# A change to a kernel

A Trainium2 kernel in Tile. Each change is traced through the code before it is run; then its result is given, and at the end why.

## The inputs

From the reference program:

~~~python
D_MODEL = 1024
BATCH = 1
SEQ = 512
DEPTH = 1
GRID_W = 64
CTX_LEN = 256
MIX_WIDTH = D_MODEL
RWKV_WIDTH = MIX_WIDTH // 2
HEAD_SIZE = 64
RWKV_HEADS = RWKV_WIDTH // HEAD_SIZE
FNET_WIDTH = MIX_WIDTH - RWKV_WIDTH
FNET_GROUPS = 8
FNET_GROUP_W = FNET_WIDTH // FNET_GROUPS
DECAY_LORA = 64
ICLR_LORA = 64
GATE_LORA = 128
N_DIR = 2
SHIFT_WIDTH = 3 * RWKV_WIDTH + N_DIR * (DECAY_LORA + ICLR_LORA + GATE_LORA)
IN_WIDTH = SHIFT_WIDTH + FNET_WIDTH
N_EXPERTS = 32
TOP_K = 4
D_FF = D_MODEL
SWIGLU_LIMIT = 7.0
SWIGLU_ALPHA = 1.702
EXPERT_BLOCK = 128
DEEPNORM_ALPHA = (2.0 * DEPTH) ** 0.25
DEEPNORM_BETA = (8.0 * DEPTH) ** -0.25
LN_EPS = 1e-5
GN_EPS = 64e-5
DEPTH_2 = 2
HEAD_DIM = 64
Q_BLOCK = 128
ROPE_THETA = 10000.0
EPS = 1e-6
NSA_HEADS = 8
NSA_KV_GROUPS = 2
NSA_CMP_LEN = 32
NSA_CMP_STRIDE = 16
NSA_CMP_HIDDEN = 128
NSA_SEL_LEN = 64
NSA_SEL_TOPK = 16
NSA_WINDOW = 512
FORCE_SCORE = 1e9
NSA_WIDTH = NSA_HEADS * HEAD_DIM
NSA_KV_WIDTH = NSA_KV_GROUPS * HEAD_DIM
def setup_inputs(seed=0):
    out = dict(first_inputs(seed))
    for name, value in second_inputs(seed + 1).items():
        if name != "x":
            out[name + "_2"] = value
    return out
def setup_inputs(seed=0):
    import zlib
    import numpy as np
    out = dict(_drawn_inputs(seed))
    spreads = {}
    factors = {'c_ctx': 2.88,
     'b_ada': 3.591,
     'w2_decay': 8.0,
     'a0': 3.39,
     'a2_iclr': 3.948,
     'r_k': 7.457,
     'k_k': 5.135,
     'k_a': 5.708,
     'gn_g': 8.0,
     'gn_b': 8.0,
     'b_fno': 8.0,
     'b_router': 8.0,
     'b1': 8.0,
     'b2': 8.0,
     'norm_g_2': 3.075,
     'mem_norm_g_2': 8.0,
     'nsa_q_norm_2': 8.0,
     'nsa_k_norm_2': 8.0,
     'cmp_pe_k_2': 8.0,
     'cmp_pe_v_2': 4.24,
     'fox_q_norm_2': 8.0,
     'fox_k_norm_2': 8.0,
     'mem_q_norm_2': 8.0,
     'mem_k_norm_2': 8.0}
    for name, (base, spread) in spreads.items():
        noise = np.random.default_rng([zlib.crc32(name.encode()), seed]).standard_normal(out[name].shape)
        drawn = base * np.exp(spread * noise) if base else spread * noise
        out[name] = __import__('jax').numpy.asarray(drawn.astype(out[name].dtype))
    for name, factor in factors.items():
        out[name] = (out[name] * factor).astype(out[name].dtype)
    return out
~~~

## The kernel

This version passes the check below. Parts that the changes do not touch are left out, as marked.

~~~python
from contextlib import ExitStack
import numpy as np
import concourse.bass as bass
import concourse.tile as tile
from concourse import mybir
from concourse.masks import make_identity
F = mybir.dt.float32
R = mybir.dt.float32r
I32 = mybir.dt.int32
AF = mybir.ActivationFunctionType
OP = mybir.AluOpType
AX = mybir.AxisListType
PSUM = bass.MemoryType.PSUM
# ... lines 14 to 18 left out
def consts1():
    T, C = 512, 64
# ... lines 21 to 56 left out
    at = [(round(x[0], 6), j, i, x[1]) if isinstance(x, tuple) else (0, j, i, x) for j, l in enumerate(lists) for i, x in enumerate(l)]
# ... lines 58 to 66 left out
        def f():
            if j == 0:
                loads[0]()
            if j + 1 < len(loads):
                loads[j + 1]()
            parts[j]()
        return f
    return [step(j) for j in range(len(parts))]
class Blk1:
    def __init__(self, tc, ins, ctx, ident, ones, ps, dram):
        self.tc, self.nc, self.i, self.ps, self.dram = tc, tc.nc, ins, ps, dram
        self.ident, self.ones, self.ctx = ident, ones, ctx
        self.c = ctx.enter_context(tc.tile_pool(name="f1c", bufs=1, side="right"))
    def psum(self, name="ps"):
        return self.ps.tile([128, 512], F, name=name, tag="ps", bufs=self.nps)
# ... lines 82 to 84 left out
    def params(self, tmp):
        nc, I, c = self.nc, self.i, self.c
# ... lines 87 to 106 left out
        nc.tensor.transpose(p[:, :108], rows, self.ident[:108, :108])
# ... lines 108 to 124 left out
    def mod_in(self, tmp):
        nc, I = self.nc, self.i
# ... lines 127 to 134 left out
        nc.tensor.transpose(p[:, :16], cr, self.ident[:16, :16])
        self.cc = self.c.tile([128, 8, 2], F, name="ccol")
        nc.vector.tensor_copy(self.cc, p[:, :16].rearrange("p (a k) -> p k a", a=2))
    def mod_first(self, wr, pool):
        nc, I, c = self.nc, self.i, self.c
# ... lines 140 to 144 left out
            def f():
                w = wr.tile([128, 2, 512], F, name="wada")
                nc.sync.dma_start(w, wa[k * 128:(k + 1) * 128, h * 1024:h * 1024 + 1024].rearrange("p (a n) -> p a n", n=512))
                for a in range(2):
                    q = h * 2 + a
                    nc.tensor.matmul(ps[q][32 * q:32 * q + 2], self.cc[:, k, :], w[:, a, :], start=(k == 0), stop=(k == 7), tile_position=(0, 32 * q))
            return f
        def last():
# ... lines 153 to 156 left out
            for r in range(4):
                nc.tensor.transpose(p[:, r * 128:(r + 1) * 128], mr[:, r * 128:(r + 1) * 128], self.ident)
# ... lines 159 to 168 left out
    def mod_rest(self, pool):
        nc, I = self.nc, self.i
        wa = I["w_ada"][0]
        self.modD = self.dram.tile([6, 1024], F, name="modR")
        acc, raw = {}, {}
        def load(q):
            def f():
                h, k = q // 8, q % 8
                w = raw[q] = pool.tile([128, 1024], F, name="mraw", tag="mraw", bufs=2)
                nc.sync.dma_start(w, wa[k * 128:(k + 1) * 128, 2048 + h * 1024:3072 + h * 1024])
# ... lines 179 to 212 left out
    def memory(self, pool):
        nc, I = self.nc, self.i
        M = {}
        self.memD = self.dram.tile([128, 8, 256], F, name="memD")
# ... lines 217 to 219 left out
            M["T"] = pool.tile([128, 8, 256], F, name="memT")
# ... lines 221 to 227 left out
        def turn(t, k0):
            def f():
                p = self.psum()
                for k in range(4):
                    nc.tensor.transpose(p[:, k * 128:(k + 1) * 128], M["x"][:, t, (k0 + k) * 128:(k0 + k + 1) * 128], self.ident)
                nc.scalar.activation(M["T"][:, k0:k0 + 4, t * 128:(t + 1) * 128], p.rearrange("p (k t) -> p k t", t=128), AF.Copy)
                if (t, k0) == (1, 4):
                    nc.scalar.dma_start(self.memD, M["T"])
# ... lines 236 to 250 left out
    def front(self):
        tc, nc, I, c = self.tc, self.nc, self.i, self.c
        self.x0 = self.dram.tile([512, 1024], F, name="x0D")
        with tc.tile_pool(name="fh", bufs=1) as hp, tc.tile_pool(name="ft", bufs=1) as tmp, tc.tile_pool(name="fw", bufs=2) as wp:
            hlat = [hp.tile([128, 8, 512], R, name=f"hl{j}") for j in "hl"]
            early = ExitStack()
            e1 = early.enter_context(tc.tile_pool(name="fe", bufs=1))
            hctx = [e1.tile([128, 8, 256], R, name=f"hc{j}") for j in "hl"]
            with tc.tile_pool(name="fx", bufs=1) as xp, tc.tile_pool(name="fwa", bufs=4) as wr:
# ... lines 260 to 270 left out
                for t, src in zip(gb, (I["ln0_g"], I["ln0_b"])):
                    nc.scalar.dma_start(t[0:1], src.rearrange("(a n) -> a n", a=1))
                for t in gb:
                    for a in range(2):
                        p, cs = self.psum(), slice(a * 512, (a + 1) * 512)
# ... lines 276 to 281 left out
                def turn(t):
                    def f():
                        nc.vector.tensor_scalar(xs[t], xs[t], mv[:, t, 0:1], mv[:, t, 1:2], op0=OP.subtract, op1=OP.mult)
                        for k0 in (0, 4):
                            p = self.psum()
                            for k in range(4):
                                nc.tensor.transpose(p[:, k * 128:(k + 1) * 128], xs[t][:, (k0 + k) * 128:(k0 + k + 1) * 128], self.ident)
# ... lines 289 to 297 left out
                for k in range(8):
                    for a, (s, (hh, hl)) in enumerate(((slice(0, 512), hlat), (slice(512, 768), hctx))):
# ... lines 300 to 339 left out
            def group(c0, n, ctx, evac):
                def load(j):
                    def f():
                        cs = slice(c0 + j * 128, c0 + j * 128 + 128)
                        raw = raws[c0, j] = wp.tile([128, 8, 128], F, name="wraw")
                        nc.sync.dma_start(raw, w[:, cs].rearrange("(k p) n -> p k n", p=128))
# ... lines 346 to 386 left out
            self.kD, self.knD, self.vD = [self.dram.tile([128, 6, 4, 2, 128], F, name=n) for n in ("kD", "knD", "vD")]
            self.rD = self.dram.tile([128, 4, 4, 2, 128], F, name="rD")
            self.gdD = self.dram.tile([128, 2, 512], F, name="gdD")
            self.fD = self.dram.tile([128, 4, 512], F, name="fD")
# ... lines 391 to 402 left out
                def f(j, pl, pq):
                    t = tmp.tile([128, 768], F, name="vt", tag="vt", bufs=3)
                    shift(pl, pq, ch + j, t[:, 256:768], t[:, 0:256] if ctx else None)
                    spill(dst, j, t)
# ... lines 407 to 414 left out
            def ev_f(j, pl, pq):
                t = tmp.tile([128, 512], F, name="fe", tag="sh1", bufs=2)
# ... lines 417 to 436 left out
    def norm_keys(self, pool, spill):
        nc = self.nc
        ss = pool.tile([128, 4, 768], F, name="kn")
        for hp in range(4):
            nc.scalar.activation(ss[:, hp], self.k[:, hp], AF.Square, scale=self.col("kk", hp))
            for s in (slice(0, 512), slice(512, 768)):
# ... lines 443 to 449 left out
            nc.vector.scalar_tensor_tensor(ss[:, hp], self.k[:, hp], self.col("kk", hp), ss[:, hp], op0=OP.mult, op1=OP.mult)
            spill(self.knD, hp, ss[:, hp])
    def open_wkv(self):
        tc, nc, I = self.tc, self.nc, self.i
        self.yD = [self.dram.tile([512, 512], F, name=f"yD{d}") for d in range(2)]
        self.prD = self.dram.tile([128, 4, 4, 2, 128], F, name="prD")
        self.vtD = [self.dram.tile([512, 512], F, name=f"vtD{d}") for d in range(2)]
        self.gnD = [[self.dram.tile([128, 512], F, name=f"gnD{d}{u}") for u in range(2, 5)] for d in range(2)]
        wc = self.wA = self.ctx.enter_context(tc.tile_pool(name="wA", bufs=1, side="right", reuse_waits="tile"))
# ... lines 459 to 464 stand in the diff
    def get(self, u, k):
        return self.U[u][k] if u < 6 else []
    def head(self):
        g = self.get
        return spread(g(0, "a1"), HD[0], HD[1]) + spread(g(0, "a2"), HD[2], HD[3]) + spread(g(0, "s"), HD[4], HD[5]) + spread(g(1, "a1"), HD[6], HD[7])
    def wkv(self):
        tc, nc = self.tc, self.nc
        get = self.get
        self.xa.append(self.keep(tc.tile_pool(name="xa1", bufs=1, reuse_waits="tile")))
        with tc.tile_pool(name="wB", bufs=1, reuse_waits="tile") as wc, tc.tile_pool(name="wx", bufs=2, reuse_waits="tile") as wx:
            self.wB, self.wx = wc, wx
            self.xa.append(wc)
            self.fd += [wc.tile([128, 4, 4, 64], F, name=f"fd{a}") for a in (1, 2)]
            self.xb = [wc.tile([128, 4, 128], F, name=f"xb{a}") for a in range(2)]
            for t in self.fd[1:] + self.xb:
# ... lines 480 to 489 left out
            play(*ls)
    def tt(self, name):
        return self.ttile([128, 4, 4, 64], name)
    def ttile(self, shape, name):
        j = self.ntt % (self.nt[0] + self.nt[1])
        self.ntt += 1
        if self.wB is None or j < self.nt[0]:
            return self.wA.tile(shape, F, name=name, tag="t", bufs=self.nt[0])
# ... lines 498 to 504 stand in the diff
        S = {"u": u}
        def load():
            for nm, src, on in (("k", self.kD, True), ("kn", self.knD, True), ("r", self.rD, lat)):
                if on:
                    S[nm] = self.tt(nm)
                    nc.sync.dma_start(S[nm].rearrange("p h n t -> p (h n t)"), src[:, u - (6 - src.shape[1])].rearrange("p h d t -> p (h d t)"))
        def lora(i):
            def f():
                w, src, nm = ((self.w2[0], self.lw, "sw"), (self.w2[1], self.la, "a"))[i]
                dst = S[nm] = self.tt(nm)
                for d in range(2):
                    hd = slice(d * 64, d * 64 + 64)
                    c0 = u * 128
                    cs = slice(c0, c0 + 128)
                    if d == 1:
                        c0 = 255 - c0 if u < 2 else 767 + 256 - c0
                        cs = slice(c0, c0 - 128 if c0 >= 128 else None, -1)
# ... lines 522 to 524 left out
                    for hp in range(4):
                        nc.scalar.activation(dst[:, hp, 2 * d:2 * d + 2, :].rearrange("p n t -> p (n t)"), p[:, hp * 128:(hp + 1) * 128], AF.Tanh,
                                             bias=self.hb[:, i * 8 + d * 4 + hp:i * 8 + d * 4 + hp + 1], scale=0.5)
                nc.scalar.activation(dst, dst, AF.Copy, bias=0.5, scale=0.5)
            return f
        def expo1():
            sw = S["sw"]
            c = S["c"] = self.tt("cum")
            for hp in range(4):
# ... lines 534 to 540 stand in the diff
            nc.gpsimd.tensor_copy(pcc, e1[:, :, :, 63])
        def keys1():
            a = S["a"]
            kd = S["kd"] = self.tt("kd")
            for hp in range(4):
                nc.scalar.activation(kd[:, hp], a[:, hp], AF.Identity, scale=self.col("ka", hp), bias=self.kx[:, hp:hp + 1])
            nc.gpsimd.tensor_tensor(a, a, S["kn"], op=OP.mult)
            nc.gpsimd.tensor_tensor(kd, kd, S["k"], op=OP.mult)
        def keys2():
            bk = S["bk"] = self.wA.tile([128, 4, 4, 2, 64], F, name="bk", tag="bk", bufs=1)
            nc.vector.tensor_tensor(bk[:, :, :, 0, :], S["a"], S["e2"], op=OP.mult)
            nc.vector.tensor_tensor(bk[:, :, :, 1, :], S["kd"], S["e2"], op=OP.mult)
        def keys3():
            ar = S["ar"] = self.ubuf(u, [128, 4, 2, 4, 2, 64], "ar")
            kn = S["kn"]
            for h in range(2):
                p = slice(h * 64, h * 64 + 64)
                nc.vector.tensor_tensor(ar[p, :, h, :, 0, 1:], kn[p, :, :, 1:], S["e1"][p, :, :, :63], op=OP.mult)
                nc.gpsimd.tensor_copy(ar[p, :, h, :, 0, 0], kn[p, :, :, 0])
        def keys4():
            ar, r = S["ar"], S["r"]
            for h in range(2):
                p = slice(h * 64, h * 64 + 64)
                nc.vector.tensor_tensor(ar[p, :, h, :, 1, :], r[p], S["e1"][p], op=OP.mult)
            nc.gpsimd.tensor_tensor(S["kd"], S["kd"], r, op=OP.mult)
            nc.sync.dma_start(self.prD[:, u - 2].rearrange("p h d t -> p (h d t)"), S["kd"].rearrange("p h n t -> p (h n t)"))
        def gram(hp):
            def f():
                bk, ar = S["bk"], S["ar"]
                if hp == 0:
                    S["lm"] = self.ubuf(u, [128, 2, 4, 4, 64], "lm")
                lm = S["lm"]
                w = 2 if lat else 1
                for h in range(2):
                    p = slice(h * 64, h * 64 + 64)
                    o = slice(64 - h * 64, 128 - h * 64)
# ... lines 577 to 579 left out
                    nc.vector.tensor_tensor(lm[64:128, h, hp], pg[0:64, :, 0, :], self.msk[0:64, None, 128:192].to_broadcast([64, 4, 64]), op=OP.mult)
                    mk = self.msk[64:128, :128].rearrange("p (a t) -> p a t", t=64)[:, None, 0:w, :].to_broadcast([64, 4, w, 64])
                    nc.vector.tensor_tensor(ar[o, hp, h, :, 0:w, :], pg[64:128, :, 0:w, :], mk, op=OP.mult)
                    if lat:
                        nc.vector.tensor_tensor(lm[0:64, h, hp], pg[0:64, :, 1, :], self.msk[0:64, None, 64:128].to_broadcast([64, 4, 64]), op=OP.mult)
            return f
        def move():
            lm = S["lm"]
            scr = self.dram.tile([2, 32, 32, 32], F, name="scN", tag="scN", bufs=3)
            for b in range(2):
                nc.sync.dma_start(scr[b].rearrange("c s t -> s c t"), lm[64 + 32 * b:96 + 32 * b].rearrange("p h a n t -> p (h a n) t")[:, :, 32 * b:32 * b + 32])
            N = S["N"] = self.ttile([128, 32, 32], "N")
            for a in range(2):
                nc.sync.dma_start(N[a * 64:(a + 1) * 64], scr.rearrange("b c s t -> (b c) s t"))
        def turn():
            bk = S["bk"]
            bkt = S["bkt"] = self.xa[u % 3].tile([128, 4, 4, 128], F, name="bkt", tag=f"S{4 + u % 3}", bufs=1)
            for n in range(4):
                p = self.psum()
                for hp in range(4):
                    nc.tensor.transpose(p[:, hp * 128:(hp + 1) * 128], bk[:, hp, n].rearrange("p a t -> p (a t)"), self.ident)
                nc.scalar.activation(bkt[:, n], p.rearrange("p (h c) -> p h c", c=128), AF.Copy)
        def solve(a, b):
# ... lines 603 to 613 stand in the diff
                    nc.vector.tensor_tensor(tm[:, :m, :w], Fm[:, :m, s:s + 1].to_broadcast([128, m, w]),
# ... lines 615 to 661 stand in the diff
        return self.sv[d, k]
    def chain(self, S):
        nc, wx, u = self.nc, self.wx, S["u"]
        L = {}
        def fill(d, i):
            def f():
                if (d, i) == (0, 0):
                    L["v"] = self.tt("v")
                    nc.sync.dma_start(L["v"].rearrange("p h n t -> p (h n t)"), self.vD[:, u].rearrange("p h d t -> p (h d t)"))
                p = self.psum()
                for hp in range(4):
                    nc.tensor.transpose(p[:64, hp * 128:(hp + 1) * 128], L["v"][:, hp, 2 * d + i, :], self.ident)
                pv = p[:64].rearrange("p (a h i) -> p a h i", a=4, h=2)
                sv = self.slab(d, 2 * u + i)
                nc.scalar.activation(sv[64:128, :, 0, :], pv[:, :, 0, :], AF.Copy)
                nc.scalar.activation(sv[0:64, :, 1, :], pv[:, :, 1, :], AF.Copy)
                uv = wx.tile([128, 4, 2, 64], F, name="uv", tag=f"uv{d}", bufs=2)
                nc.scalar.activation(uv[64:128], pv, AF.Copy)
                L[d, i] = (sv, uv)
# ... lines 681 to 683 left out
                if u == 0 and i == 0:
                    nc.gpsimd.memset(sv[0:64, :, 0, :], 0.0)
                    nc.gpsimd.memset(sv[64:128, :, 1, :], 0.0)
            return f
        def X(d, i):
            def f():
                n = 2 * d + i
                sv, uv = L[d, i]
                ar = S["ar"]
                px = self.psum()
                for hp in range(4):
                    for h in range(2):
                        nc.tensor.matmul(px[h * 64:h * 64 + 64, hp * 64:hp * 64 + 64], ar[:, hp, h, n, 0, :], sv[:, hp, h, :], start=True, stop=True)
# ... lines 697 to 700 left out
                if (u, i) != (5, 1):
                    ps = L["ps", d] = wx.tile([128, 4, 64], F, name="pst", tag="pst", bufs=2)
                    for h in range(2):
                        r = slice(h * 64, h * 64 + 64)
                        nc.gpsimd.tensor_tensor(ps[r], sv[r, :, h, :], S["pc"][r, :, n:n + 1].to_broadcast([64, 4, 64]), op=OP.mult)
            return f
        def V(d, i):
            def f():
                n = 2 * d + i
                sv, uv = L[d, i]
                pu = self.psum()
                for hp in range(4):
                    nc.tensor.matmul(pu[:64, hp * 128:(hp + 1) * 128], S["fd"][:, hp, n, :], L["xb", d][:, hp, :], start=True, stop=True)
                puv = pu[:64].rearrange("p (a h i) -> p a h i", a=4, h=2)
                nc.scalar.activation(uv[0:64, 0:2], puv[:, 0:2], AF.Copy)
                nc.vector.tensor_copy(uv[0:64, 2:4], puv[:, 2:4])
            return f
        def St(d, i):
            def f():
                n = 2 * d + i
                sv, uv = L[d, i]
# ... lines 722 to 730 left out
                for h in range(2):
                    r = slice(h * 64, h * 64 + 64)
                    nc.vector.tensor_tensor(sn[r, :, h, :], t2[r], L["ps", d][r], op=OP.add)
            return f
        def Y(d, i):
            def f():
# ... lines 737 to 739 left out
                sv, uv = L[d, i]
                py = self.psum()
                for hp in range(4):
                    for h in range(2):
                        q = (hp * 2 + h) * 64
                        nc.tensor.matmul(py[:64, q:q + 64], S["ar"][:, hp, h, n, 1, :], sv[:, hp, h, :], start=True, stop=False)
                        nc.tensor.matmul(py[:64, q:q + 64], S["lm"][0:64, h, hp, n, :], uv[0:64, hp, h, :], start=False, stop=True)
# ... lines 747 to 753 left out
        nc, I = self.nc, self.i
# ... lines 755 to 771 left out
    def fourier(self):
        nc, X = self.nc, self.X
        def first():
            cw = X["cw"] = self.tt("cw").rearrange("p h a (b c) -> p h (a b c)", b=1).rearrange("p h (s e) -> p h s e", s=2)
            nc.gpsimd.memset(cw, 0.0)
            for s in range(2):
                p = self.psum()
                nc.tensor.matmul(p[:64], X["dfc"][:, s * 64:(s + 1) * 64], X["wf"], start=True, stop=True)
                pv = p[:64].rearrange("p (c a e) -> p c a e", a=2, e=64)
                for a in range(2):
                    nc.scalar.activation(cw[a * 64:(a + 1) * 64, :, s, a * 64:(a + 1) * 64], pv[:, :, a, :], AF.Copy)
            self.fo = [self.xa[a].tile([128, 4, 512], R, name="fo" + "hl"[a], tag=f"S{4 + a}", bufs=1) for a in range(2)]
        def second(t, c2):
            def f():
# ... lines 786 to 789 left out
                pv = p.rearrange("p (j s e) -> p j s e", j=2, s=2)
                if c2 == 0:
                    X["z", t] = self.ttile([128, 2, 512], "zf")
                for s in range(2):
                    nc.scalar.activation(X["z", t][:, s, c2 * 256:c2 * 256 + 256].rearrange("p (j e) -> p j e", j=2), pv[:, :, s], AF.Copy)
            return f
        def third(ch, s):
            def f():
# ... lines 798 to 802 left out
                q = slice(0, 257) if s == 0 else slice(257, 512)
# ... lines 804 to 821 left out
        nc, I, X = self.nc, self.i, self.X
# ... lines 823 to 833 left out
    def gn(self, u, room, small, done):
# ... lines 835 to 842 left out
        def load(d):
            def f():
                Z["y", d], Z["q", d], Z["v", d], Z["p", d] = room(d)
                nc.sync.dma_start(Z["y", d], self.yD[d][r0:r0 + 128, :])
                nc.sync.dma_start(Z["v", d], self.vtD[d][r0:r0 + 128, :])
                nc.sync.dma_start(Z["p", d].rearrange("p (h t) -> p h t", t=128), self.prD[:, u - 2, :, d, :])
                if d == 0:
                    Z["s"] = small.tile([128, 2, 8], F, name="gns", tag="gns", bufs=2)
            return f
        def mean(d):
            def f():
                m = Z["m", d] = small.tile([128, 8], F, name="gnm", tag="gnm", bufs=2)
                nc.vector.tensor_reduce(m, hd(Z["y", d]), axis=AX.X, op=OP.add)
                nc.vector.tensor_scalar(m, m, -1.0 / 64, None, op0=OP.mult)
                nc.gpsimd.tensor_tensor(hd(Z["y", d]), hd(Z["y", d]), bc(m), op=OP.add)
                nc.scalar.activation(Z["q", d], Z["y", d], AF.Square)
            return f
        def bonus(d):
            def f():
                p = self.psum()
                for hp in range(4):
                    nc.tensor.matmul(p[:, 0:8], Z["p", d][:, hp * 128:(hp + 1) * 128], X["rk"][:, d, hp, :], start=hp == 0, stop=hp == 3)
                b = small.tile([128, 8], F, name="gnb", tag="gnb", bufs=2)
                nc.scalar.activation(b, p[:, 0:8], AF.Copy)
                nc.gpsimd.tensor_tensor(hd(Z["v", d]), hd(Z["v", d]), bc(b), op=OP.mult)
                nc.gpsimd.tensor_tensor(Z["v", d], Z["v", d], X["gb"], op=OP.add)
            return f
        def var(d):
            def f():
                nc.vector.tensor_reduce(Z["s"][:, d], hd(Z["q", d]), axis=AX.X, op=OP.add)
                if d == 1:
                    self.rsqrt(Z["s"].rearrange("p d h -> p (d h)"), 64, 64e-5, small)
            return f
        def gate(d):
            def f():
                p = Z["g", d] = self.psum()
                nc.tensor.matmul(p, X["gd"][:, d, r0:r0 + 128], X["g2"][:, d, :], start=True, stop=True)
                y = Z["y", d]
                nc.vector.tensor_tensor(hd(y), hd(y), bc(Z["s"][:, d]), op=OP.mult)
                nc.gpsimd.tensor_tensor(y, y, X["gg"], op=OP.mult)
            return f
        def last(d):
            def f():
                y = Z["y", d]
                nc.vector.tensor_tensor(y, y, Z["v", d], op=OP.add)
                nc.vector.tensor_tensor(y, y, Z["g", d], op=OP.mult)
                done(d, y)
            return f
        return [load(0), load(1)], [s(d) for s in (mean, bonus, var, gate, last) for d in D]
    def gn_pieces(self):
        nc, X = self.nc, self.X
        big = {}
        def room(u, d):
            if u == 3:
                a, b = [self.ttile([128, 2, 512], n) for n in ("gna", "gnb")]
# ... lines 898 to 903 left out
        us = [self.gn(u, lambda d, u=u: room(u, d), self.wx, lambda d, y, u=u: nc.scalar.dma_start(self.gnD[d][u - 2], y)) for u in range(2, 5)]
# ... lines 905 to 911 left out
    def gn_end(self, pool, oh, ol, spare):
        nc, I, X = self.nc, self.i, self.X
# ... lines 914 to 919 left out
        def room(d):
# ... lines 921 to 924 left out
        loads, body = self.gn(5, room, pool, keep)
# ... lines 926 to 937 left out
        def turn(t):
            def f():
                a, b = get(0, t + 2), get(1, 5 - t)
                p = self.psum()
                for hp in range(4):
                    cs = slice(hp * 128, (hp + 1) * 128)
                    nc.tensor.matmul(p[:, cs], a[:, cs], self.ident, start=True, stop=False)
                    nc.tensor.matmul(p[:, cs], b[:, cs], rev, start=False, stop=True)
                v = p.rearrange("p (k t) -> p k t", t=128)
                ts = slice(t * 128, (t + 1) * 128)
# ... lines 948 to 951 left out
    def output(self, rw, gn, W, pool, h2, hT, setup, each):
        nc, I = self.nc, self.i
# ... lines 954 to 973 left out
        self.x1 = self.dram.tile([512, 1024], F, name="x1D")
        order = (1, 2, 0, 3)
        st = {t: pool.tile([128, 2, 6], F, name=f"ost{t}") for t in range(4)}
        def mm(p, t, kk, w, first, last):
            ts = slice(t * 128, (t + 1) * 128)
# ... lines 979 to 984 left out
        def half(t, p, c2):
            cs = slice(c2 * 512, (c2 + 1) * 512)
# ... lines 987 to 1035 left out
    def finish(self, t, xa, st, rows, pool, h2, hT):
# ... lines 1037 to 1047 left out
        for k0 in (0, 4):
            cs = slice(k0 * 128, k0 * 128 + 512)
            nc.vector.tensor_tensor(h[:, cs], xh[:, cs], rows["G"][:, cs], op=OP.mult)
            nc.vector.tensor_tensor(h[:, cs], h[:, cs], rows["B"][:, cs], op=OP.add)
        def turn():
            for k0 in (0, 4):
                p = self.psum()
                for k in range(4):
                    nc.tensor.transpose(p[:, k * 128:(k + 1) * 128], h[:, (k0 + k) * 128:(k0 + k + 1) * 128], self.ident)
# ... lines 1057 to 1075 left out
    two = []
# ... lines 1077 to 1096 left out
        self.tiles, self.n, self.split = tiles, n, split
class Weights:
# ... lines 1099 to 1113 left out
    def split(self, raw, room=None):
        nc = self.nc
        raw, n = raw
        hi, lo = room or [self.par.tile([128, self.kn, 512], R, name="w" + a) for a in ("hi", "lo")]
# ... lines 1118 to 1171 left out
class Moe:
    def __init__(self, tc, ins, ctx, ident, ones, W, ps, dram, small):
        self.tc, self.nc, self.i, self.W, self.ps, self.dram = tc, tc.nc, ins, W, ps, dram
        self.ident, self.ones = ident, ones
        E = ctx.enter_context
# ... lines 1177 to 1180 left out
    def psum(self, name="ps"):
        return self.ps.tile([128, 512], F, name=name, tag="ps", bufs=self.nps)
    def consts(self):
        nc, I, c = self.nc, self.i, self.c
# ... lines 1185 to 1204 left out
    def consts2(self, pool):
        nc, I, c = self.nc, self.i, self.c
# ... lines 1207 to 1214 left out
        for a in range(2):
            t = pool.tile([128, 1024], F, name="mb1r", tag="fxh", bufs=2)
            s = slice(a * 1024, (a + 1) * 1024)
            p = slice(a * 64, a * 64 + 32)
# ... lines 1219 to 1232 left out
    def route_first(self, ixf):
        nc, c, tt = self.nc, self.c, self.t
        T = 4
        e0 = tt.tile([128, 4, T], F, name="e0")
        nc.vector.tensor_scalar(e0, ixf, 0.0, None, op0=OP.is_equal)
        s0, b0 = tt.tile([128, T], F, name="s0"), tt.tile([128, T], F, name="b0")
# ... lines 1239 to 1266 left out
    def route(self):
        nc, c, tt = self.nc, self.c, self.t
        T, E = 4, 32
# ... lines 1270 to 1273 left out
        ixf = tt.tile([128, 4, T], F, name="ixf")
# ... lines 1275 to 1278 left out
        eq = tt.tile([128, T, E], F, name="eq")
        sel = tt.tile([128, T, E], F, name="sel")
        nc.vector.tensor_tensor(sel, oh[:, 0], oh[:, 1], op=OP.add)
        nc.vector.tensor_tensor(eq, oh[:, 2], oh[:, 3], op=OP.add)
        nc.vector.tensor_tensor(sel, sel, eq, op=OP.add)
        pc = self.psum()
        all_ = tt.tile([128, E], F, name="selall")
        nc.vector.tensor_reduce(all_, sel.rearrange("p t e -> p e t"), axis=AX.X, op=OP.add)
        nc.tensor.matmul(pc[:, :E], self.ones, all_, start=True, stop=True)
        cnt = tt.tile([128, E], F, name="cnt")
        nc.vector.tensor_copy(cnt, pc[:, :E])
        key = tt.tile([128, E], F, name="key")
        nc.vector.tensor_tensor(key, cnt, self.first, op=OP.add)
        own = tt.tile([32, 1], F, name="own")
        tmp = tt.tile([32, E], F, name="rtmp")
        tm2 = tt.tile([32, E], F, name="rtm2")
        nc.vector.tensor_tensor(tmp, key[:32], self.ident[:32, :32], op=OP.mult)
# ... lines 1296 to 1300 left out
        rank = tt.tile([32, 1], F, name="rank")
        nc.vector.tensor_reduce(rank, tmp, axis=AX.X, op=OP.add)
        perm = tt.tile([32, E], F, name="perm")
# ... lines 1304 to 1306 left out
        dr = tt.tile([32, E], F, name="drank")
        nc.vector.tensor_scalar(dr, self.ident[:32, :32], rank, None, op0=OP.mult)
        cc = tt.tile([32, 1], F, name="ccol")
# ... lines 1310 to 1319 left out
        rrow = tt.tile([128, E], F, name="rrow")
        nc.vector.tensor_copy(rrow, po[:, 2 * E:3 * E])
        ohr = c.tile([128, 4, T, E], F, name="ohr")
        rk = tt.tile([128, 4, T], F, name="rk")
        big = tt.tile([128, 4, T, E], F, name="bigt")
# ... lines 1325 to 1328 left out
        selr = tt.tile([128, T, E], F, name="selr")
# ... lines 1330 to 1333 left out
        before = tt.tile([128, T, E], F, name="selb")
# ... lines 1335 to 1348 left out
    def choice(self):
        nc, c = self.nc, self.c
        mv = self.later[1]
        T = 4
# ... lines 1353 to 1360 left out
    def gates(self):
        nc, c, x_, gt = self.nc, self.c, self.x, self.gt
        ohr = self.later[2]
        T, E = 4, 32
# ... lines 1365 to 1374 left out
    def gate_sums(self):
        nc, c, x_, gt = self.nc, self.c, self.x, self.gt
        oh = self.later[0]
        T, E = 4, 32
# ... lines 1379 to 1384 left out
        for t in range(T):
            nc.tensor.transpose(p[:E, t * 128:(t + 1) * 128], G[:, t, :], self.ident)
# ... lines 1387 to 1397 left out
    def hots(self, r0, n, start, two, posm=None):
# ... lines 1399 to 1437 left out
    def transposed(self, src, n, x, k0):
# ... lines 1439 to 1441 left out
        for k in range(n):
            nc.tensor.transpose(p[:, k * m:(k + 1) * m], src[:m, k * 128:(k + 1) * 128], self.ident[:m, :m])
# ... lines 1444 to 1523 left out
    def experts(self, hD, x1, gt2):
        nc, x_, c, I = self.nc, self.x, self.c, self.i
# ... lines 1526 to 1550 left out
        def unpack(r):
            xs[r] = []
            for x, (_, _, m) in zip(xg[r], blocks(r)):
# ... lines 1554 to 1557 left out
        def up(r, cc):
# ... lines 1559 to 1564 left out
            for k0 in range(0, 8, kn):
                w = self.W.next()
                for p, xx in zip(ps, x):
# ... lines 1568 to 1577 left out
        def down(r, cc):
# ... lines 1579 to 1583 left out
            for k0 in range(0, 8, kn):
                w = self.W.next()
                for p, a in zip(ps, acts[r]):
# ... lines 1587 to 1599 left out
            for p, yy, (b, _, m) in zip(ps, y, bl):
# ... lines 1601 to 1603 left out
            def f():
                a = self.acc[t]
                nc.gpsimd.tensor_tensor(a, a, fin["gt"], op=OP.mult)
                nc.vector.scalar_tensor_tensor(a, fin[t], ALPHA, a, op0=OP.mult, op1=OP.add)
# ... lines 1608 to 1618 left out
        def collect(ys, cc, end, ot):
# ... lines 1620 to 1624 left out
            cs = slice(cc * 512, (cc + 1) * 512)
# ... lines 1626 to 1650 left out
        at = [[] for _ in every]
        tiles, rows, unp = [], [], {0: -1}
# ... lines 1653 to 1685 left out
        for n, (g, (a, r, cc)) in enumerate(every):
# ... lines 1687 to 1706 left out
            if a == 1 and r == [q for b, q, h in order(g) if (b, h) == (1, cc)][-1]:
                ready = [(y, b) for r in g for y, (b, _, _) in zip(ys[r, cc], blocks(r))]
# ... lines 1709 to 1715 left out
        nc, c, I = self.nc, self.c, self.i
# ... lines 1717 to 1726 left out
        tc, nc, x_, c, I = self.tc, self.nc, self.x, self.c, self.i
# ... lines 1728 to 1801 left out
            def f():
                p = self.psum()
                s = slice(cc * 512, (cc + 1) * 512)
                nc.tensor.matmul(p, self.GT[:, t * 128:(t + 1) * 128], b2[:, s], start=True, stop=True)
                nc.vector.tensor_tensor(self.acc[t][:, s], self.acc[t][:, s], p, op=OP.add)
# ... lines 1807 to 1818 left out
    def run(self, acc, x1, gt2):
        self.acc = acc
        with self.tc.tile_pool(name="mx", bufs=2, reuse_waits="tile") as self.x:
# ... lines 1822 to 1829 left out
def consts2():
    T = 512
# ... lines 1832 to 1845 left out
    sel = np.zeros((128, 128), np.float32)
# ... lines 1847 to 1853 left out
def merge(main, fill):
    out, a, b, j = [], 0.0, 0.0, 0
    tm, tf = sum(c for c, _ in main) or 1.0, sum(c for c, _ in fill) or 1.0
    for c, f in main:
        out.append((c, f))
        a += c
        while j < len(fill) and b / tf <= a / tm - 1e-9:
            out.append(fill[j])
            b += fill[j][0]
            j += 1
    return out + fill[j:]
class Blk2:
    def __init__(self, tc, ins, ctx, ident, ones, W, dram, xa, memD, memg):
        self.tc, self.nc, self.i, self.W, self.dram = tc, tc.nc, ins, W, dram
        self.ident, self.ones = ident, ones
        E = ctx.enter_context
# ... lines 1870 to 1876 left out
        nc, I, c = self.nc, self.i, self.b1
# ... lines 1878 to 1885 left out
        self.sel = load("sel", [128, 128], I["c_sel"])
    def small(self, l):
        nc, I, c = self.nc, self.i, self.b1
# ... lines 1889 to 1899 left out
        I = self.i
# ... lines 1901 to 1925 left out
    def psum(self, tag, bufs):
        return self.ps.tile([128, 512], F, name="ps" + tag, tag=tag, bufs=bufs)
    def tr_ps(self):
        return self.psum("t", 1)
    def S(self, n, name, dt=F, shape=(4, 512)):
# ... lines 1931 to 1938 left out
    def gemm(self, x, tiles, evac, kch=8, n=512):
# ... lines 1940 to 1968 left out
        nc.vector.tensor_tensor(lo, v, hi.bitcast(F), op=OP.subtract)
# ... lines 1970 to 1996 left out
    def q_pair(self, src, bufs=4):
# ... lines 1998 to 2020 left out
        nc.vector.tensor_tensor(kl, p, kh.bitcast(F), op=OP.subtract)
# ... lines 2022 to 2074 left out
            def f():
                st[i]["pT"] = b2.tile([128, 512], F, name="pT", tag="pT", bufs=2)
                self.exps(st[i]["pT"], st[i]["p"], (i + 1) * 128, i % 2)
            return f
        def C(i):
            def f():
                if i == 0:
                    H["po"] = self.psum("o", 1)
                po, (_, _, v, _, _, done) = H["po"], get()
                for j in range(i + 1):
                    nc.tensor.matmul(po[:, i * 64:i * 64 + 64], st[i]["pT"][:, j * 128:(j + 1) * 128], v(j),
                                     start=(j == 0), stop=(j == i))
                if i == 3:
                    done(po[:, :256].rearrange("p (i d) -> p i d", d=64), H["d"])
# ... lines 2089 to 2103 left out
            def f():
                if t % 2 == 0:
                    xn[t // 2] = self.S(places[t // 2], "xn", shape=(2, 1024))
                self.x[t] = self.x_tile(t)
                r = xn[t // 2][:, t % 2]
                nm[t] = self.norm(xs(t), r, r, self.grow, *self.x[t])
# ... lines 2110 to 2129 left out
            def f():
                x = M["x"][:, k].rearrange("p (t n) -> p t n", n=128)
                g = self.memg[:, l * 8 + k:l * 8 + k + 1]
                hi, lo = (p[:, :, k] for p in M["p"])
                nc.scalar.activation(hi, x, AF.Copy, scale=g)
                nc.vector.scalar_tensor_tensor(lo, x, g, hi.bitcast(F), op0=OP.mult, op1=OP.subtract)
# ... lines 2136 to 2151 left out
            def f():
                if t == 0:
                    self.rsqrt(M["ss"][:, 0:2].rearrange("p t h -> p (t h)"), 128)
                zv = M["km"][:, t, :].rearrange("p (h d) -> p h d", d=128)
                nc.vector.tensor_tensor(zv, zv, self.bc(M["ss"][:, t, :], 4, 128), op=OP.mult)
                nc.gpsimd.tensor_tensor(zv, zv, self.gm[:, 1, None, :].to_broadcast([128, 4, 128]), op=OP.mult)
            return f
        def tr(h):
            def f():
                p = self.tr_ps()
                for a in range(2):
                    for t in range(2):
                        nc.tensor.transpose(p[:, a * 256 + t * 128:a * 256 + (t + 1) * 128], M["km"][:, t, (h + a) * 128:(h + a + 1) * 128], self.ident)
                nc.scalar.activation(M["kv"][:, h // 2, :], p, AF.Copy)
# ... lines 2166 to 2169 left out
        nc, I, b2 = self.nc, self.i, self.b2
# ... lines 2171 to 2204 left out
    def layer(self, l, dst):
        nc, I, b1, b2 = self.nc, self.i, self.b1, self.b2
# ... lines 2207 to 2216 left out
            def f(t):
                if t == 0:
                    z[key] = self.S(n, key)
                return z[key][:, t, :]
            return f
        def to_sb(key, n, sums=None):
            s = slot(key, n)
            def f(t, p):
                d = s(t)
                nc.scalar.activation(d, p, AF.Copy)
                if sums is not None:
                    c0, heads, hd = sums
                    if t == 0:
                        z["ss" + key] = self.ss(key, heads)
                    self.sums(t, p, c0, heads, hd, z["ss" + key])
# ... lines 2232 to 2234 left out
            def f(t, p):
                d = s(t)
                nc.scalar.activation(d, p, AF.Tanh, scale=0.5)
                nc.vector.scalar_tensor_tensor(d, d, 1.0, p, op0=OP.add, op1=OP.mult)
# ... lines 2239 to 2245 left out
            def f(t):
                def g():
                    zv = z[key][:, t, :].rearrange("p (h d) -> p h d", d=d)
                    nc.vector.tensor_tensor(zv, zv, self.bc(z["ss" + key][:, t, :], heads, d), op=OP.mult)
                    nc.gpsimd.tensor_tensor(zv, zv, gain[:, None, :].to_broadcast([128, heads, d]), op=OP.mult)
                return (0.1, g)
# ... lines 2252 to 2254 left out
                def f(t, p):
                    us = z["u"][:, t, c * 512:(c + 1) * 512]
                    g = z[key][:, t, :]
                    if first:
                        nc.vector.scalar_tensor_tensor(us, g, 1.0, p, op0=OP.add, op1=OP.mult)
                    else:
                        nc.vector.scalar_tensor_tensor(g, g, 1.0, p, op0=OP.add, op1=OP.mult)
                        nc.gpsimd.tensor_tensor(us, us, g, op=OP.add)
# ... lines 2263 to 2265 left out
            def f(t):
                def g():
                    if t == 0:
                        z[key + "h"], z[key + "l"] = self.S(nh, key + "h", R), self.S(nl, key + "l", R)
                    ts = slice(t * 128, (t + 1) * 128)
                    self.tr_split(z[key][:, t, :], z[key + "h"][:, :, ts], z[key + "l"][:, :, ts])
                return (0.5, g)
# ... lines 2273 to 2275 left out
        one = self.gemm(xt, T4, to_sb("mq", 1, (0, 4, 128))) + merge(scaled("mq", 4, 128, gm[:, 0]), self.gemm(xt, T4, silu2("om", 2)))
# ... lines 2277 to 2299 left out
                def f():
                    st[i]["pT"] = b2.tile([128, 512], F, name="pT", tag="pT", bufs=2)
                    self.exps(st[i]["pT"], st[i]["p"], 256, i % 2)
                return f
            def C(i):
                def f():
                    po = self.psum("o", 1)
                    for j in range(2):
                        nc.tensor.matmul(po[:, :128], st[i]["pT"][:, j * 128:(j + 1) * 128], vm[:, j, hs], start=(j == 0), stop=(j == 1))
                    d = st[i]["d"][:, 0:1]
                    nc.vector.reciprocal(d, d)
                    o = z["om"][:, i, hs]
                    nc.vector.scalar_tensor_tensor(o, po[:, :128], d, o, op0=OP.mult, op1=OP.mult)
# ... lines 2313 to 2352 left out
        self.run(merge(self.pipeline(sum([mem_head(h) for h in range(4)], [])), fill))
# ... lines 2354 to 2397 left out
            def f(t):
                def g():
                    zv = z[key][:, t, c0:c0 + heads * 64].rearrange("p (h d) -> p h d", d=64)
                    nc.vector.tensor_tensor(zv, zv, self.bc(z["ss" + key][:, t, :], heads, 64), op=OP.mult)
                    self.rope_apply(zv, heads, z["tab"][:, t, :])
                return (0.1, g)
# ... lines 2404 to 2410 left out
        self.run(merge(self.pipeline(sum([fox_head(h) for h in range(8)], [])), fill))
# ... lines 2412 to 2423 left out
                def f():
                    p = self.tr_ps()
                    nc.tensor.transpose(p[:, :66], z["fl"][:66, wi, 2 * j:2 * j + 2, :].rearrange("p m d -> p (m d)"), self.ident[:66, :66])
                    st[j] = b2.tile([128, 66], F, name="ft", tag="ft", bufs=3)
                    nc.scalar.activation(st[j], p[:, :66], AF.Copy)
                return (0.1, f)
            def mm(j):
                def f():
                    if j == 0:
                        st["pab"] = self.psum("o", 1)
                    nc.tensor.matmul(st["pab"][:66, :256], st[j], st["w1"][:, j].rearrange("p a h -> p (a h)"), start=(j == 0), stop=(j == 7))
# ... lines 2435 to 2479 left out
        def comp_unit(g, i):
            st = {}
            def A():
# ... lines 2483 to 2487 left out
                sv = s[:, :128].rearrange("p (r n) -> p r n", n=32)
                pcx = st["p"] = b2.tile([128, 128], F, name="pcx", tag="pcx")
                pv = pcx.rearrange("p (r n) -> p r n", n=32)
# ... lines 2491 to 2512 left out
            def f():
                hd["nq", h], hd["nq", h + 1] = self.q_pair(lambda t: z["nq"][:, t, h * 64:h * 64 + 128])
# ... lines 2515 to 2553 left out
            def f():
                if h == 0:
                    up[t] = self.x_tile(t)
                self.tr_split(z["u"][:, t, h * 512:(h + 1) * 512], up[t][0][:, h * 4:h * 4 + 4], up[t][1][:, h * 4:h * 4 + 4])
            return (0.5, f)
        self.run(merge([u_tr(t, 0) for t in T4], self.gemm(parts("oa"), T4, add_u(False)("g1", 1), kch=4)))
# ... lines 2560 to 2566 left out
            def f(t, p):
                s = xres(t)[:, c * 512:(c + 1) * 512]
                nc.vector.scalar_tensor_tensor(s, p, 0.25, s, op0=OP.mult, op1=OP.add)
                if last:
                    nc.sync.dma_start(dst[t * 128:(t + 1) * 128, c * 512:(c + 1) * 512], s)
                elif c == 1:
                    nc.sync.dma_start(dst[t * 128:(t + 1) * 128, :], xres(t))
# ... lines 2574 to 2590 left out
def build(tc, i, out, stop=None, dbg=None):
    nc=tc.nc
    with ExitStack() as top:
        E=top.enter_context
        pc=E(tc.tile_pool(name="top",bufs=1))
        dr=E(tc.tile_pool(name="dr",bufs=1,space=bass.MemoryType.DRAM))
        ident=pc.tile([128,128],F,name="ident"); make_identity(nc,ident)
# ... lines 2598 to 2602 left out
        with ExitStack() as one:
# ... lines 2604 to 2614 left out
            with ps("ps2") as b.ps, tc.tile_pool(name="ho",bufs=1,reuse_waits="tile") as ho:
# ... lines 2616 to 2618 left out
                with tc.tile_pool(name="op",bufs=1,reuse_waits="tile") as op:
# ... lines 2620 to 2623 left out
                with tc.tile_pool(name="mt",bufs=1,reuse_waits="tile") as m.t:
# ... lines 2625 to 2655 left out
~~~

## The check

Each version is built for the chip and then run in the instruction-level simulator with its race detector on. The run must end, and the outputs must be finite and agree with the reference within bounds. A version can fail by a data race, a semaphore race, a deadlock, NaN or inf, wrong values, a read of memory that it has not written, or a refusal by the build. The simulator fills memory that was never written with NaN and refuses most reads of bytes that still belong to an earlier tile. Tile gives a tile its slot at its first write; tiles of one tag take their slots in the order in which the code first writes them, while other ready work may be reordered; a deadlock over slots is found when the kernel is built.

## Change 1, to the kernel above

~~~diff
--- before.py
+++ after.py
@@ -459,6 +459,9 @@
         self.wB = None
         self.fd = [wc.tile([128, 4, 4, 64], F, name="fd0")]
         nc.gpsimd.memset(self.fd[0], 0.0)
+        self.fp = wc.tile([128, 33, 32], F, name="fp")
+        nc.gpsimd.memset(self.fp, 0.0)
+        self.ft = wc.tile([128, 16, 32], F, name="ftm")
         self.sv = {}
         self.ntt = 0
         self.U = [self.unit(u) for u in range(6)]
@@ -498,7 +501,7 @@
         return self.wB.tile(shape, F, name=name, tag="t", bufs=self.nt[1])
     def ubuf(self, u, shape, name):
         return (self.wB if u % 3 else self.wA).tile(shape, F, name=name, tag=f"{name}{u % 3}", bufs=1)
-    nt = (8, 4)
+    nt = (6, 4)
     def unit(self, u):
         nc = self.nc
         lat = u >= 2
@@ -534,7 +537,7 @@
                 nc.vector.tensor_tensor_scan(c[:, hp].rearrange("p n t -> p (n t)"), self.rst, sw[:, hp].rearrange("p n t -> p (n t)"), 0.0, OP.mult, OP.add)
         def expo2():
             c = S["c"]
-            e1, e2 = S["e1"], S["e2"] = self.tt("e1"), self.tt("e2")
+            e1, e2 = S["e1"], S["e2"] = S["sw"], c
             nc.scalar.activation(e1, c, AF.Exp, scale=-KAP)
             nc.scalar.activation(e2, c, AF.Exp, scale=KAP)
             pcc = S["pc"] = self.wA.tile([128, 4, 4], F, name="pcc", tag="pcc", bufs=4)
@@ -603,11 +606,10 @@
             def f():
                 N = S["N"]
                 if a == 0:
-                    room = self.ttile([128, 2, 16, 32], "Fm")
-                    S["F"], S["T"] = room[:, 0], room[:, 1]
+                    S["F"], S["T"] = self.fp[:, 1:33:2], self.ft
                     nc.gpsimd.memset(S["F"], 0.0)
                     for j in range(2):
-                        nc.gpsimd.memset(S["F"][j * 64:(j + 1) * 64].rearrange("p s t -> p (s t)")[:, j::34], 1.0)
+                        nc.gpsimd.memset(self.fp[j * 64:(j + 1) * 64].rearrange("p s t -> p (s t)")[:, 32 + j:32 + j + 15 * 66 + 1:66], 1.0)
                 Fm, tm = S["F"], S["T"]
                 for s in range(a, min(b, 31)):
                     w, m = 31 - s, s // 2 + 1
@@ -615,47 +617,56 @@
                                             N[:, s:s + 1, s + 1:].to_broadcast([128, m, w]), op=OP.mult)
                     nc.vector.tensor_tensor(Fm[:, :m, s + 1:], Fm[:, :m, s + 1:], tm[:, :m, :w], op=OP.add)
             return f
-        def back():
-            Fm = S["F"]
-            re = S["re"] = self.ttile([128, 32, 32], "re")
-            fe = S["fe"] = self.ttile([128, 32, 32], "fe")
-            for a in range(2):
-                nc.vector.tensor_copy(re[32:64].rearrange("p t (i a) -> p a i t", a=2)[:, a], Fm[a * 64:a * 64 + 32])
-            scf = self.dram.tile([2, 32, 32, 32], F, name="scF", tag="scF", bufs=3)
-            sce = self.dram.tile([32, 32, 32], F, name="scE", tag="scE", bufs=3)
-            for a in range(2):
-                nc.sync.dma_start(scf.rearrange("b c (i a) t -> a (b c) i t", a=2)[a], Fm[a * 64:(a + 1) * 64])
-            nc.sync.dma_start(sce, re[32:64])
-            nc.sync.dma_start(fe[0:32], scf[1].rearrange("c s t -> s c t"))
-            nc.sync.dma_start(fe[64:96], sce.rearrange("c a b -> a c b"))
-            fd = S["fd"] = self.fd[u % 3]
-            for b in range(2):
-                for h in range(2):
-                    q = h * 64 + 32 * b
-                    nc.sync.dma_start(fd[q:q + 32, :, :, 32 * b:32 * b + 32].rearrange("p a n t -> p (a n) t"),
-                                      scf[b, h * 16:h * 16 + 16].rearrange("c s t -> s c t"))
+        def back(g):
+            def f():
+                if g == 0:
+                    S["fd"], S["f1"] = self.fd[u % 3], self.ttile([32, 32, 32], "f1")
+                p = self.psum()
+                for j in range(8):
+                    t = 8 * g + j
+                    for a in range(2):
+                        h = slice(a * 64, a * 64 + 64)
+                        nc.tensor.matmul(p[0:32, j * 64:j * 64 + 64], self.fp[h, 1 - a:33 - a, t], self.ident[h, h], start=a == 0, stop=a == 1)
+                pv = p[0:32].rearrange("p (t b h c) -> p b h c t", b=2, h=2, c=16)
+                for b in range(2):
+                    for h in range(2):
+                        q = h * 64 + 32 * b
+                        nc.scalar.activation(S["fd"][q:q + 32].rearrange("p a n t -> p (a n) t")[:, :, 32 * b + 8 * g:32 * b + 8 * g + 8], pv[:, b, h], AF.Copy)
+                nc.scalar.activation(S["f1"][:, 8 * g:8 * g + 8, :], p[0:32].rearrange("p (t b c) -> p t b c", b=2, c=32)[:, :, 1], AF.Copy)
+            return f
+        def back0(g):
+            def f():
+                if g == 0:
+                    S["f0"] = self.ttile([128, 16, 2, 32], "f0")
+                    S["re"] = S["f0"][0:32].rearrange("p i a c -> p (i a c)").rearrange("p (c t) -> p c t", t=32)
+                p = self.psum()
+                sel = self.ident.rearrange("p (a b c) -> p a b c", a=2, b=2)[:, :, 0]
+                for j in range(8):
+                    nc.tensor.matmul(p[0:32, j * 64:j * 64 + 64].rearrange("p (a c) -> p a c", a=2), S["F"][:, 8 * g + j, :], sel, start=True, stop=True)
+                nc.scalar.activation(S["f0"][64:96, 8 * g:8 * g + 8].rearrange("p i a c -> p (i a c)"), p[0:32], AF.Copy)
+            return f
         def merge(q):
             def f():
-                re, fe, lm = S["re"], S["fe"], S["lm"].rearrange("p h a n t -> p (h a n) t")
+                re, f0, lm = S["re"], S["f0"], S["lm"].rearrange("p h a n t -> p (h a n) t")
                 p = self.psum()
                 for j in range(16):
                     c = q * 16 + j
-                    nc.tensor.matmul(p[0:32, j * 32:(j + 1) * 32], lm[64:96, c, 32:64], fe[64:96, c, :], start=True, stop=True)
-                nc.scalar.activation(re[0:32, q * 16:(q + 1) * 16], p[0:32].rearrange("p (c t) -> p c t", t=32), AF.Copy)
+                    nc.tensor.matmul(p[0:32, j * 32:(j + 1) * 32], lm[64:96, c, 32:64], f0[64:96, :, :, c].rearrange("p i a -> p (i a)"), start=True, stop=True)
+                nc.scalar.activation(re[:, q * 16:(q + 1) * 16], p[0:32].rearrange("p (c t) -> p c t", t=32), AF.Copy)
             return f
         def merge2(q):
             def f():
-                re, fe = S["re"], S["fe"]
+                re, f1 = S["re"], S["f1"]
                 p = self.psum()
                 for j in range(16):
                     c = q * 16 + j
-                    nc.tensor.matmul(p[0:32, j * 32:(j + 1) * 32], re[0:32, c, :], fe[0:32, c, :], start=True, stop=True)
+                    nc.tensor.matmul(p[0:32, j * 32:(j + 1) * 32], re[:, c, :], f1[:, :, c], start=True, stop=True)
                 nc.scalar.activation(S["fd"][q * 64:q * 64 + 32, :, :, 32:64], p[0:32].rearrange("p (a n t) -> p a n t", n=4, t=32), AF.Copy)
             return f
         a2 = [keys2, keys3] + ([keys4] if lat else []) + [gram(q) for q in range(4)] + [move, turn]
         sv = list(range(32))
         return {"S": S, "a1": [load, lora(0), lora(1), expo1, expo2, keys1], "a2": a2,
-                "s": [solve(a, b) for a, b in zip(sv, sv[1:])], "b": [back], "m": [merge(0), merge(1), merge2(0), merge2(1)]}
+                "s": [solve(a, b) for a, b in zip(sv, sv[1:])], "b": [back0(0), back0(1)] + [back(g) for g in range(4)], "m": [merge(0), merge(1), merge2(0), merge2(1)]}
     def slab(self, d, k):
         if (d, k) not in self.sv:
             self.sv[d, k] = self.wx.tile([128, 4, 2, 64], F, name="sv", tag=f"sv{d}", bufs=2)
~~~

### Trace

1. The hunks, in order.
- `open_wkv`: new untagged tiles in `wA`: `fp` [128,33,32], zeroed on GpSimd, and `ft` [128,16,32].
- `nt` goes from (8,4) to (6,4): two fewer slots of tag "t" in `wA`.
- `expo2`: `e1` reuses `S["sw"]` and `e2` reuses `c`.
- `solve`: F becomes `fp[:, 1:33:2]`, T becomes `ft`, and the seed memset is re-indexed.
- `back`: the DRAM round trip is replaced by `back(g)` (PE, PSUM tag "ps", `fd`, `f1`) and `back0(g)` (`f0`, `re`).
- `merge` and `merge2` get new operands, and list "b" grows from 1 step to 6.

2. Space. `wA` loses two slots of 4096 B and gains 4224 + 2048 B per partition, so it shrinks by 1920 B.

3. `expo2`. Is `sw` read after being overwritten? The scan in `expo1` is the only printed reader of its finished values. `activation(e1, c, ...)` reads `c` before `activation(e2, c, ...)` overwrites it in place, and Tile tracks that write-after-read. `pcc`, `keys2`, `keys3` and `keys4` read only `e1` and `e2`, whose values are unchanged.

4. Seed indices. The old `[:, j::34]` over 512 elements hit (row i, column 2i+j) for i = 0..15. F row i is now `fp` row 1+2i, at flat index 32(1+2i)+2i+j = 32+j+66i. For j=0 that gives 32, 98, ..., 1022, with stop 1023. For j=1 it gives 33, ..., 1023, with stop 1024. That is 16 elements each, inside 1056. Even rows keep the zeros from `open_wkv`, since solve writes only `Fm`.

5. `back(g)` values. Partition a·64+b·32+c, F row i, holds row s=2i+a of matrix (b,c), as the old `scf` rearrange shows. For a=0 the stationary operand is `fp[0:64, 1:33, t]`: column m is row m+1, which is F row m/2 for even m and zero for odd m. For a=1 it is `fp[64:128, 0:32, t]`: column m is row m, which is F row (m−1)/2 for odd m. The sum is out[s, (j,b,c)] = F_bc[s,t]. With c = h·16+c', `pv[:, b, h]` is [32,16,8] and lands in `fd[q:q+32]` columns 32b+8g onward, as the old DMA placed it. For g=3, b=1 the columns are 56..63. `f1[s,t,c]` = F_1c[s,t], and `f1[:, :, c]` equals the old `fe[0:32, c, :]`.

6. Written-bits in `back(g)`. Matmuls run in program order, so each pair (start at a=0, add at a=1) ends before the next `start` clears the bank's bits. At j=1 the clear leaves the j=0 data in place. No two groups are open together.

7. Row tiles in `back(g)`. The deciding line is `nc.tensor.matmul(p[0:32, j * 64:j * 64 + 64], self.fp[h, 1 - a:33 - a, t], self.ident[h, h], start=a == 0, stop=a == 1)` with `h = slice(a * 64, a * 64 + 64)`. At a=0 both operands start at partition 0 with K=64. At a=1 both start at partition 64. The Trainium skill, "TensorE: Matmul & The Clock Gate", states that a matmul's row position follows the operands' start partition, and that matmuls in distinct row groups run concurrently, starting about 4 ns apart. These two are therefore different row tiles. Both write `p[0:32, j*64:j*64+64]`: one bank, quadrant 0, the same 64 columns.

Does anything separate them? Between the two matmuls Tile gives queue order only, and the code places no wait or other instruction there. The Trainium skill, "PSUM — Partial Sum Buffer", states that different row tiles may not access one bank at the same time, that software must synchronise them, and that such writes into one bank and quadrant raised the collision error at four or more fp32 columns. Here there are 64. The sequence for g=0 is rows 0, 64, 0, 64, ... over 16 matmuls into a single `p`, so every neighbouring pair conflicts. This is a PSUM bank conflict, first at u=0, g=0, j=0.

The printed matmuls in `X`, `V` and `Y` differ. In `Y` the pair uses row ranges 0:128 and 0:64, which overlap and both start at partition 0.

8. `back0(g)`. `sel` is the identity's columns 0..31 and 64..95, which selects partitions a·64+c (b=0). The stationary `S["F"][:, i, :]` is [128,32], so out[t,(a,c)] = F_0c[2i+a, t]. This is copied to `f0[64:96, i, a, c]`, and `f0[64:96,:,:,c]` flattened over (i a) is [t, s] with a uniform step of 32. The old `fe[64:96][t,c,s]` held the same values. All 8 matmuls use K=128 from partition 0, one row tile. g=0,1 cover i = 0..15.

9. `merge` and `merge2`. `re` aliases `f0[0:32]`, which is disjoint from `f0[64:96]`. `merge(0)` and `merge(1)` write c = 0..31 before `merge2` reads it. Each PSUM tile sees one row start: 64 in `merge`, 0 in `merge2`. `merge2` writes `fd` rows q·64..q·64+31, columns 32:64, which `back` does not touch. The lower-left blocks keep their memset zeros.

10. Shared `fp` and `ft`. Is unit u+1's `memset(S["F"], 0.0)` traced before unit u's `back` steps read `fp`? F formerly had a tile per unit, and now all six units share one. If it is traced earlier, the values are wrong without a race. The ordering is set in lines 480 to 489, which are left out.

11. Slots of tag "t". Each unit drops `e1`, `e2`, `Fm`, `re` and `fe` and adds `f0` and `f1`. `sw` and `cum` now live until `keys3`/`keys4` and `keys2`.

In `head`, with `wB` None, all tiles come from the 6 `wA` slots. Unit 0 takes k, kn, sw, a, cum and kd, which is six. k is released after `keys1`; a, cum and kd after `keys2`; kn and sw after `keys3`. N then takes one slot, and unit 1's a1 needs six more beside it: its k, kn, sw, a and cum fill the other five. `kd` needs a sixth while k is live until `kd * k`, so it waits for N.

N is released at the end of unit 0's solve. If `keys1` of unit 1 is traced earlier, the wait sits on ScalarE and GpSimd, while the remaining solve steps run on VectorE and do not depend on it. Whether this closes a cycle depends on `HD` and `spread`, which are left out. No cycle follows from the printed lines.

12. Weighing. Indices, shapes and written-bits close in steps 3 to 6, 8 and 9. The slot deadlock and the shared-`fp` ordering are possible but rest on omitted lines. The alternating row tiles into one bank in `back(g)` follow from a printed line and occur on every schedule. The forecast is a failure by PSUM bank conflict at the first `back(0)`.

Verdict before the run: it fails with a data race (chance of passing: 24 in 100).

### Result

The version failed with a data race.

~~~text
PsumBankConflict: PSUM bank conflict (core 0): PE WRITE(ps_2243) and the earlier PE WRITE(ps_2243) both use PSUM bank 7, partitions 0-31, and nothing orders them: the earlier instruction is PE instruction #939 and engine PE is only synchronized with PE instructions through #918. PSUM collision: two Tensor Engine matmuls from different row tiles (stationary operands at SBUF partitions 0 and 64, tiling mode 64x32) write the same PSUM bank quadrant (partitions 0-31 and 0-31) without ordering. The PE array runs different row tiles of one tiling mode concurrently; on trn2 this is NRT error 1004 (PSUM_COLLISION) at 4 or more fp32 columns per matmul and silently wrong sums at 1-2 columns.
Prior Instruction I-2244 :  PE Matmult out=[dt.float32@ps_2243_set:[[512, 32], [1, 64]]] in=[dt.float32@ident_60_set:[[128, 64], [1, 64]], dt.float32@fp_1425_set+32:[[1056, 64], [32, 32]]] start_tensor_calc=True stop_tensor_calc=False tile_size=(64, 32) tile_position=(0, 0) 
Current Instruction I-2245 :  PE Matmult out=[dt.float32@ps_2243_set:[[512, 32], [1, 64]]] in=[dt.float32@ident_60_set+8256:[[128, 64], [1, 64]], dt.float32@fp_1425_set+67584:[[1056, 64], [32, 32]]] start_tensor_calc=False stop_tensor_calc=True tile_size=(64, 32) tile_position=(64, 0) 
~~~

## Trying a fix

Step 7 found this fault. The message's partitions 0 and 64 are the two `h` slices, and `I-2244` and `I-2245` are the a=0 and a=1 matmuls. The pair needs one row tile: full-height operands, with the zeros of `ident[:, h]` masking the other half.

~~~diff
--- before.py
+++ after.py
@@ -627,5 +627,5 @@
                     for a in range(2):
                         h = slice(a * 64, a * 64 + 64)
-                        nc.tensor.matmul(p[0:32, j * 64:j * 64 + 64], self.fp[h, 1 - a:33 - a, t], self.ident[h, h], start=a == 0, stop=a == 1)
+                        nc.tensor.matmul(p[0:32, j * 64:j * 64 + 64], self.fp[:, 1 - a:33 - a, t], self.ident[:, h], start=a == 0, stop=a == 1)
                 pv = p[0:32].rearrange("p (t b h c) -> p b h c t", b=2, h=2, c=16)
                 for b in range(2):
~~~

Both matmuls now start at partition 0 with K=128, so queue order suffices. `ident[:, h]` selects the same 64 partitions as before, and the other half adds zero times finite numbers, since `fp` is zeroed whole. No tile, slot or byte is added. The remaining risk is the order of the next unit's `memset(S["F"], 0.0)` against the reads of the shared `fp`, set by left-out lines; it weighs moderately. Chance of passing: 80 in 100.

The patched version passed the check.

The pass confirms that one row tile per PSUM tile is enough here; the patched version was not run on a chip. The patch cures the fault, keeps the whole change and adds no wait. `back0`, `merge` and `merge2` each keep one row start per PSUM tile and need no mending. The forecast left the order of the shared `fp` to left-out lines.

## Why change 1 failed

The rule comes from the Trainium skill, "PSUM — Partial Sum Buffer": different row tiles of one tiling mode may not write one bank quadrant unless software orders them, and queue order does not. Before the change `back` had no matmul: it moved the data by vector copies and DMAs. On a chip the page and the message both give error 1004 for writes this wide.

The trace in hindsight. Step 7 decided it, and it holds. The offsets in the message (32 and 67584 in `fp`, 0 in `ps`) give g=0 and j=0. It does not name the unit, so u=0 is only likely.

One clause of step 6 does not hold for the failing version: it takes program order to mean that each pair ends before the next `start`. Neighbouring matmuls there alternate row tiles, which can run concurrently. The clause holds for the patched version, where all sixteen matmuls of a `back(g)` use one row tile.

Steps 10 and 11 left open what `play`, `HD` and `spread` decide. The patched version keeps the shared `fp`, `ft` and `nt = (6, 4)` and passed, so neither the ordering of units nor the slot count was a fault in the check; the failing version also built, which excludes the slot deadlock. The patch changes only the operands' partition ranges, so the pass also supports the indices in steps 4, 5, 8 and 9.

To carry over. When a change slices matmul operands by partition half, compare the start partitions of neighbouring matmuls that write one PSUM tile: different row tiles that write the same bank quadrant with no wait between them can collide, even inside one start/stop group. Full-height operands with a column slice of the identity select the same half from a single row tile, provided that the other half holds finite numbers.
